# A change to a kernel

A Trainium2 kernel in Tile. Each change is traced through the code before it is run; then its result is given, and at the end why.

## The inputs

From the reference program:

~~~python
D_MODEL = 2048
BATCH = 1
SEQ = 256
DEPTH = 1
N_BRANCH = 3
NORM_EPS = 1e-6
POOL_WINDOWS = (2, 4, 8, 16)
POOL_GROUPS = 4
POOL_WIDTH = D_MODEL // 2
POOL_GROUP_DIM = POOL_WIDTH // POOL_GROUPS
SSM_INNER = D_MODEL
SSM_HEAD_DIM = 64
SSM_HEADS = SSM_INNER // SSM_HEAD_DIM
SSM_GROUPS = 4
SSM_HEADS_PER_GROUP = SSM_HEADS // SSM_GROUPS
SSM_STATE = 128
SSM_CONV = 4
SSM_CONV_DIM = SSM_INNER + 2 * SSM_GROUPS * SSM_STATE
SSM_CHUNK = 128
SC_WIDTH = D_MODEL // 2
SC_KERNEL = 3
IN_SPLITS = (POOL_WIDTH, POOL_WIDTH, SSM_INNER, SSM_CONV_DIM, SSM_HEADS, SC_WIDTH, SC_WIDTH, SC_WIDTH, SC_WIDTH, N_BRANCH * D_MODEL)
IN_PROJ_DIM = 2 * POOL_WIDTH + SSM_INNER + SSM_CONV_DIM + SSM_HEADS + 4 * SC_WIDTH + N_BRANCH * D_MODEL
kernel_name = 'hybrid_pool_ssd_shortconv_gated_merge'
_first_inputs = setup_inputs
_narrow_inputs = setup_inputs
~~~

The reference program's inputs, by name, type and shape:

~~~text
x: float32 [1, 256, 2048]
norm_w: float32 [1, 2048]
w_in: float32 [1, 2048, 17440]
b_gate: float32 [1, 6144]
pool_w: float32 [1, 4, 256, 256]
pool_scale: float32 [1, 1024]
ssm_conv_w: float32 [1, 4, 3072]
ssm_conv_b: float32 [1, 3072]
ssm_dt_bias: float32 [1, 32]
ssm_a_log: float32 [1, 32]
ssm_d: float32 [1, 32]
ssm_norm_w: float32 [1, 2048]
sc_conv_w: float32 [1, 3, 1024]
w_br_pool: float32 [1, 1024, 2048]
w_br_ssm: float32 [1, 2048, 2048]
w_br_conv: float32 [1, 1024, 2048]
w_out: float32 [1, 2048, 2048]
final_norm_w: float32 [2048]
~~~

## The kernel

This version passes the check below.

~~~python
from contextlib import ExitStack
import numpy as np
import concourse.bass as bass
import concourse.tile as tile
from concourse import mybir
from concourse._compat import with_exitstack
F32 = mybir.dt.float32
F32R = mybir.dt.float32r
AF = mybir.ActivationFunctionType
ALU = mybir.AluOpType
PSUM = bass.MemoryType.PSUM
P = 128
D = 2048
SEQ = 256
KT = D // P
WIN = (2, 4, 8, 16)
EPS = 1e-6
O_PU, O_PG, O_Z, O_XBC, O_DT = 0, 1024, 2048, 4096, 7168
O_CB, O_CC, O_CV, O_CG, O_GATE = 7200, 8224, 9248, 10272, 11296
IN_CHUNKS = (
    [("z", 0, [(O_DT, 32), (O_Z, 384)])]
    + [("z", i, [(O_Z + 384 + 416 * (i - 1), 416)]) for i in range(1, 5)]
    + [("xbc", j, [(O_XBC + 256 * j, 256)]) for j in (8, 9, 10, 11, 0, 1, 2, 3, 4, 5, 6, 7)]
    + [(s, j, [(o + 256 * j, 256)]) for s, o in (("pu", O_PU), ("pg", O_PG)) for j in range(4)]
    + [("gate", n, [(O_GATE + 512 * n, 512)]) for n in range(4)]
    + [(s, j, [(o + 256 * j, 256)]) for j in range(4) for s, o in (("cv", O_CV), ("cc", O_CC), ("cg", O_CG), ("cb", O_CB))]
    + [("gate", 4 * b + n, [(O_GATE + 2048 * b + 512 * n, 512)]) for b in (2, 1) for n in range(4)]
)
FIRST = (1, 1, 2, 2, 2, 2, 2, 2, 2)
OUT_CHUNKS = (512, 512, 512, 256, 256)
def pieces(n, kt):
    per = 1024 // n
    return (per,) * (kt // per)
def in_layout():
    where, off = {}, 0
    for c, (s, j, cols) in enumerate(IN_CHUNKS):
        n, k0, ps = sum(w for _, w in cols), 0, []
        for kts in FIRST if c == 0 else pieces(n, KT):
            ps.append((off, k0, kts))
            off += P * kts * n
            k0 += kts
        where[s, j] = (n, ps)
    return where, off
def chunk_layout(k, widths):
    res, off = [], 0
    for n in widths:
        k0, ps = 0, []
        for kts in pieces(n, k):
            ps.append((off, k0, kts))
            off += P * kts * n
            k0 += kts
        res.append((n, ps))
    return res
S_PS, S_CW, S_CB, S_SC = 0, 8, 104, 128
S_DTB, S_AL, S_D, S_INV, S_END = 152, 184, 216, 248, 312
C_ID, C_U, C_V, C_ONE, C_END = 0, 128, 256, 384, 512
@with_exitstack
def body(ctx, tc, x, xT, w_in, w_bp, w_bs, w_bc, w_o, pool_w, rows, smalls, consts, out):
    nc = tc.nc
    V, A, T, G = nc.vector, nc.scalar, nc.tensor, nc.gpsimd
    dma = nc.sync.dma_start
    one = ctx.enter_context(tc.tile_pool(name="one", bufs=1))
    wp = ctx.enter_context(tc.tile_pool(name="wp", bufs=3))
    g4 = ctx.enter_context(tc.tile_pool(name="g4", bufs=16))
    s2 = ctx.enter_context(tc.tile_pool(name="s2", bufs=2))
    pmm = ctx.enter_context(tc.tile_pool(name="pmm", bufs=4, space=PSUM))
    ptp = ctx.enter_context(tc.tile_pool(name="ptp", bufs=2, space=PSUM))
    pss = ctx.enter_context(tc.tile_pool(name="pss", bufs=2, space=PSUM))
    drm = ctx.enter_context(tc.tile_pool(name="drm", bufs=1, space=bass.MemoryType.DRAM))
    def g4t(name, shape=(P, 2, 512), dt=F32):
        return g4.tile(list(shape), dt, name=name, tag="g4")
    def s2t(name, bufs=2, dt=F32):
        return s2.tile([P, 512], dt, name=name, tag=name, bufs=bufs)
    def s1t(name, bufs=2):
        return s2.tile([P, SEQ], F32, name=name, tag=name, bufs=bufs)
    warm = s2t("sg")
    G.memset(warm, 0.0)
    wps = pss.tile([P, 512], F32, name="warm", tag="ss")
    for n in (512, 512, 256):
        T.matmul(wps[:, :n], warm[:, :P], warm[:, :n], start=True, stop=True)
    def load_split(src, off, kts, n, keep=False):
        raw = wp.tile([P, 1024], F32, name="raw", tag="raw", bufs=4)
        m = kts * n
        dma(out=raw[:, :m], in_=src[off:off + P * m].rearrange("(p m) -> p m", p=P))
        pool, th, tl = (g4, "g4", "g4") if keep else (wp, "wh", "wl")
        wh = pool.tile([P, 1024], F32R, name="wh", tag=th)
        wl = pool.tile([P, 1024], F32R, name="wl", tag=tl)
        with tc.high_priority(4000):
            A.activation(wh[:, :m], raw[:, :m], AF.Copy)
            V.tensor_tensor(out=wl[:, :m], in0=raw[:, :m], in1=wh[:, :m].bitcast(F32), op=ALU.subtract)
        return [w[:, :m].rearrange("p (k n) -> p k n", k=kts) for w in (wh, wl)]
    def pmm2():
        return [pmm.tile([P, 512], F32, name="acc", tag="acc") for _ in range(2)]
    def mm3(acc, hi, lo, wh, wl, n, first, last):
        T.matmul(acc[:, :n], hi, wh, start=first, stop=False)
        T.matmul(acc[:, :n], hi, wl, start=False, stop=False)
        T.matmul(acc[:, :n], lo, wh, start=False, stop=last)
    def tokens(src, n, ps, parts, kt, before=None):
        acc = pmm2()
        for off, k0, kts in ps:
            if before is not None:
                before(k0, kts)
            wh, wl = load_split(src, off, kts, n)
            for j in range(kts):
                hi, lo = parts(k0 + j)
                for t in range(2):
                    ts = slice(t * P, (t + 1) * P)
                    mm3(acc[t], hi[:, ts], lo[:, ts], wh[:, j], wl[:, j], n, k0 + j == 0, k0 + j == kt - 1)
        return acc
    def mmw(acc, wh, wl, hl, first, last):
        a, h = acc.rearrange("p (i s) -> p i s", i=2), hl.rearrange("p i s -> p (i s)")
        if not last:
            T.matmul(acc, wh, h, start=first, stop=False)
        T.matmul(a[:, 1], wl, hl[:, 0], start=False, stop=False)
        if last:
            T.matmul(acc, wh, h, start=False, stop=True)
    def channels(src, ps, hl, kt, acc):
        for off, k0, kts in ps:
            wh, wl = load_split(src, off, kts, SEQ)
            for j in range(kts):
                for b in range(2):
                    bs = slice(b * P, (b + 1) * P)
                    mmw(acc[b], wh[:, j, bs], wl[:, j, bs], hl[:, k0 + j], k0 + j == 0, k0 + j == kt - 1)
        return acc
    def whole(dst, acc):
        half = s1t("half", 2)
        A.copy(half, acc[:, SEQ:])
        V.tensor_tensor(out=dst, in0=acc[:, :SEQ], in1=half, op=ALU.add)
    where, _ = in_layout()
    xw = one.tile([P, KT + KT * SEQ], F32, name="xw", tag="yA")
    hl = one.tile([P, KT, 2, SEQ], F32R, name="hl", tag="hl")
    sqs = one.tile([P, SEQ], F32, name="sqs")
    def xk(k):
        return xw[:, KT + k * SEQ:KT + (k + 1) * SEQ]
    def load_h(k0, kts):
        a, b = KT + k0 * SEQ if k0 else 0, KT + (k0 + kts) * SEQ
        dma(out=xw[:, a:b], in_=xT[:, a:b])
        for k in range(k0, k0 + kts):
            A.activation(hl[:, k, 0], xk(k), AF.Copy, scale=xw[:, k:k + 1])
            V.scalar_tensor_tensor(out=hl[:, k, 1], in0=xk(k), scalar=xw[:, k:k + 1], in1=hl[:, k, 0].bitcast(F32), op0=ALU.mult, op1=ALU.subtract)
            if k == 0:
                A.activation(sqs, xk(k), AF.Square)
            else:
                sq = s1t("cin")
                A.activation(sq, xk(k), AF.Square)
                G.tensor_tensor(out=sqs, in0=sqs, in1=sq, op=ALU.add)
    def hparts(k):
        return hl[:, k, 0], hl[:, k, 1]
    def in_tokens(s, j, before=None):
        n, ps = where[s, j]
        return tokens(w_in, n, ps, hparts, KT, before)
    def in_channels(s, j):
        return channels(w_in, where[s, j][1], hl, KT, pmm2())
    zacc = [in_tokens("z", 0, load_h)]
    sm = one.tile([P, S_END], F32, name="sm")
    dma(out=sm, in_=smalls)
    cst = one.tile([P, C_END], F32, name="cst")
    dma(out=cst, in_=consts)
    ident, U, Vm, ones = (cst[:, c:c + P] for c in (C_ID, C_U, C_V, C_ONE))
    identr = one.tile([P, P], F32R, name="identr")
    V.tensor_copy(identr, ident)
    mhalf = one.tile([P, 1], F32, name="mhalf")
    G.memset(mhalf, -0.5)
    def rsqrt_mean(dst, ssum, n):
        V.tensor_scalar(dst, ssum, 1.0 / n, EPS, op0=ALU.mult, op1=ALU.add)
        G.tensor_tensor(out=dst, in0=dst, in1=mhalf.broadcast_to(list(dst.shape)), op=ALU.pow)
    rstd = one.tile([P, 2], F32, name="rstd")
    rrow = one.tile([P, SEQ], F32, name="rrow")
    ssq = pss.tile([P, 512], F32, name="ssq", tag="ss")
    for t in range(2):
        T.matmul(ssq[:, SEQ + t:SEQ + t + 1], sqs[:, t * P:(t + 1) * P], ones[:, :1], start=True, stop=True)
    rsqrt_mean(rstd, ssq[:, SEQ:SEQ + 2], D)
    for t in range(2):
        diag = s1t("sgc")
        V.tensor_scalar(diag[:, :P], ident, rstd[:, t:t + 1], None, op0=ALU.mult)
        T.matmul(ssq[:, t * P:(t + 1) * P], ones, diag[:, :P], start=True, stop=True)
    V.tensor_copy(rrow, ssq[:, :SEQ])
    zacc.append(in_tokens("z", 1))
    for k in range(KT):
        hk = s1t("ac")
        V.scalar_tensor_tensor(out=hk, in0=xk(k), scalar=xw[:, k:k + 1], in1=rrow, op0=ALU.mult, op1=ALU.mult)
        A.activation(hl[:, k, 0], hk, AF.Copy)
        V.tensor_tensor(out=hl[:, k, 1], in0=hk, in1=hl[:, k, 0].bitcast(F32), op=ALU.subtract)
    sz = [g4t(f"sz{g}") for g in range(4)]
    dtr = one.tile([P, 2, 32], F32, name="dtr")
    done = 0
    for i in range(5):
        acc = zacc[i] if i < 2 else in_tokens("z", i)
        skip, n = (32, 416) if i == 0 else (0, 416)
        for t in range(2):
            r = rstd[:, t:t + 1] if i < 2 else 1.0
            if i == 0:
                V.scalar_tensor_tensor(out=dtr[:, t], in0=acc[t][:, :32], scalar=r, in1=sm[:, S_DTB:S_DTB + 32], op0=ALU.mult, op1=ALU.add)
            sg = s2t("sg")
            A.activation(sg[:, :n - skip], acc[t][:, skip:n], AF.Sigmoid, scale=r)
            lo = done
            while lo < done + n - skip:
                hi = min(done + n - skip, (lo // 512 + 1) * 512)
                V.scalar_tensor_tensor(out=sz[lo // 512][:, t, lo % 512:lo % 512 + hi - lo], in0=acc[t][:, skip + lo - done:skip + hi - done], scalar=r, in1=sg[:, lo - done:hi - done], op0=ALU.mult, op1=ALU.mult)
                lo = hi
        done += n - skip
    e, u, q, dt, la = (one.tile([P, 2, 32], F32, name=f"dt_{k}") for k in ("e", "u", "q", "dt", "la"))
    V.scalar_tensor_tensor(out=e, in0=dtr, scalar=-1.0, in1=dtr, op0=ALU.mult, op1=ALU.min)
    A.activation(e, e, AF.Exp)
    ea = one.tile([P, 32], F32, name="ea")
    A.activation(ea, sm[:, S_AL:S_AL + 32], AF.Exp)
    V.tensor_scalar(u, e, 2.0, None, op0=ALU.add)
    V.reciprocal(u, u)
    V.tensor_tensor(out=e, in0=e, in1=u, op=ALU.mult)
    V.tensor_tensor(out=u, in0=e, in1=e, op=ALU.mult)
    V.tensor_scalar(q, u, 1.0 / 17.0, None, op0=ALU.mult)
    for m in (15, 13, 11, 9, 7, 5, 3):
        V.scalar_tensor_tensor(out=q, in0=q, scalar=1.0 / m, in1=u, op0=ALU.add, op1=ALU.mult)
    V.scalar_tensor_tensor(out=q, in0=q, scalar=1.0, in1=e, op0=ALU.add, op1=ALU.mult)
    V.tensor_scalar(u, dtr, 0.0, None, op0=ALU.max)
    V.scalar_tensor_tensor(out=dt, in0=q, scalar=2.0, in1=u, op0=ALU.mult, op1=ALU.add)
    for t in range(2):
        V.scalar_tensor_tensor(out=la[:, t], in0=dt[:, t], scalar=-1.0, in1=ea, op0=ALU.mult, op1=ALU.mult)
    cps = pss.tile([P, 2, P], F32, name="cps", tag="ss")
    for t in range(2):
        T.matmul(cps[:32, t], la[:, t], U, start=True, stop=True)
    cumT = one.tile([32, 2, P], F32, name="cumT")
    V.tensor_copy(cumT, cps[:32])
    cumd = drm.tile([2, 32, P], F32, name="cumd")
    dma(out=cumd.rearrange("t h l -> h t l"), in_=cumT)
    dps = pss.tile([P, 4, 32], F32, name="dps", tag="ss")
    for t in range(2):
        T.transpose(out=dps[:, t], in_=cumT[:, t], identity=ident[:32, :32])
    T.matmul(dps[:, 2], Vm, la[:, 0], start=True, stop=True)
    T.matmul(dps[:, 3], U, la[:, 1], start=True, stop=True)
    cum = one.tile([P, 2, 32], F32, name="cum")
    V.tensor_copy(cum, dps[:, :2])
    dec = one.tile([P, 2, 32], F32, name="dec")
    A.activation(dec, dps[:, 2:], AF.Exp)
    def conv(acc, xin, taps, bias):
        if bias is None:
            A.activation(acc, xin, AF.Copy, scale=taps[-1])
        else:
            A.activation(acc, xin, AF.Identity, scale=taps[-1], bias=bias)
        for back in range(1, len(taps)):
            V.scalar_tensor_tensor(out=acc[:, back:], in0=xin[:, :SEQ - back], scalar=taps[-1 - back], in1=acc[:, back:], op0=ALU.mult, op1=ALU.add)
    xs = [g4t(f"xs{g}") for g in range(4)]
    BT = g4t("BT", (P, 4, SEQ))
    CT = g4t("CT", (P, 4, SEQ))
    def xbc(j):
        acc = in_channels("xbc", j)
        tp = None if j >= 8 else ptp.tile([P, 2, 2, P], F32, name="tpx", tag="tp")
        for b in range(2):
            blk = 2 * j + b
            cin, ac, sg = s1t("cin"), s1t("ac"), s1t("sgc")
            whole(cin, acc[b])
            conv(ac, cin, [sm[:, S_CW + 4 * blk + i:S_CW + 4 * blk + i + 1] for i in range(4)], sm[:, S_CB + blk:S_CB + blk + 1])
            A.activation(sg, ac, AF.Sigmoid)
            o = s1t("xc") if j < 8 else (BT if j < 10 else CT)[:, blk % 4]
            V.tensor_tensor(out=o, in0=ac, in1=sg, op=ALU.mult)
            if j < 8:
                for t in range(2):
                    T.transpose(out=tp[:, t, b], in_=o[:, t * P:(t + 1) * P], identity=ident)
        if j < 8:
            c0 = 256 * (j % 2)
            A.copy(xs[j // 2][:, :, c0:c0 + 256], tp.rearrange("p t b c -> p t (b c)"))
    for j in (8, 9, 10, 11, 0, 1, 2, 3, 4, 5, 6, 7):
        xbc(j)
    def split_T(src, hiT, loT, t, nb=4):
        n = nb * P
        sh, sl = s2t("sh", 1, F32R), s2t("sl", 1, F32R)
        A.activation(sh[:, :n], src, AF.Copy)
        V.tensor_tensor(out=sl[:, :n], in0=src, in1=sh[:, :n].bitcast(F32), op=ALU.subtract)
        for part, dst, cp in ((sh, hiT, A.copy), (sl, loT, V.tensor_copy)):
            tp = ptp.tile([P, 512], F32, name="tp", tag="tp")
            for b in range(nb):
                T.transpose(out=tp[:, b * P:(b + 1) * P].bitcast(F32R), in_=part[:, b * P:(b + 1) * P], identity=identr)
            cp(dst[:, :, t * P:(t + 1) * P], tp[:, :n].rearrange("p (b s) -> p b s", b=nb))
    def heads(ap, t, h0, nh, w):
        return ap[:, t, h0:h0 + nh].unsqueeze(2).broadcast_to([P, nh, w])
    def by_head(ap):
        return ap.rearrange("p (h d) -> p h d", h=8)
    yTs = [None] * 4
    carry = {}
    def ssd(g, t):
        h0 = 8 * g
        if t == 0:
            cb = pss.tile([P, 512], F32, name="cb", tag="ss")
            T.matmul(cb[:, :SEQ], BT[:, g, :P], CT[:, g, :], start=True, stop=True)
            T.matmul(cb[:, SEQ:SEQ + P], BT[:, g, P:], CT[:, g, P:], start=True, stop=True)
            mcb = s2.tile([P, 3, P], F32, name="mcb", tag="mcb", bufs=1)
            V.tensor_tensor(out=mcb[:, 0], in0=cb[:, :P], in1=U, op=ALU.mult)
            V.tensor_tensor(out=mcb[:, 1], in0=cb[:, SEQ:SEQ + P], in1=U, op=ALU.mult)
            V.tensor_copy(mcb[:, 2], cb[:, P:SEQ])
            yTs[g] = (g4t("yh", (P, 4, SEQ), F32R), g4t("yl", (P, 4, SEQ), F32R))
            nw = s2t("nw", bufs=2)
            dma(out=nw, in_=rows[0:1, 512 * g:512 * (g + 1)].broadcast_to([P, 512]))
            xde = s2t("xde", 1)
            carry[g] = mcb, nw, xde
        mcb, nw, xde = carry[g]
        gm = s2.tile([P, 8, P], F32, name="gm", tag="gm", bufs=2)
        dma(out=gm, in_=cumd[t:t + 1, h0:h0 + 8].broadcast_to([P, 8, P]))
        for h in range(8):
            V.tensor_scalar(gm[:, h], gm[:, h], cum[:, t, h0 + h:h0 + h + 1], 0.0, op0=ALU.subtract, op1=ALU.min)
        A.activation(gm, gm, AF.Exp)
        V.tensor_tensor(out=gm, in0=gm, in1=mcb[:, t].unsqueeze(1).broadcast_to([P, 8, P]), op=ALU.mult)
        xg = by_head(xs[g][:, t])
        xd = s2t("xd", 1)
        V.tensor_tensor(out=by_head(xd), in0=xg, in1=heads(dt, t, h0, 8, 64), op=ALU.mult)
        yp = pss.tile([P, 512], F32, name="yp", tag="ss")
        for h in range(8):
            T.matmul(yp[:, 64 * h:64 * h + 64], gm[:, h], xd[:, 64 * h:64 * h + 64], start=True, stop=True)
        y = s2t("y", 1)
        V.tensor_tensor(out=by_head(y), in0=xg, in1=sm[:, S_D + h0:S_D + h0 + 8].unsqueeze(2).broadcast_to([P, 8, 64]), op=ALU.mult)
        V.tensor_tensor(out=y, in0=yp, in1=y, op=ALU.add)
        if t == 0:
            V.tensor_tensor(out=by_head(xde), in0=by_head(xd), in1=heads(dec, 0, h0, 8, 64), op=ALU.mult)
        else:
            yo = pss.tile([P, 512], F32, name="yo", tag="ss")
            T.matmul(yo, mcb[:, 2], xde, start=True, stop=True)
            yf = s2t("yf", bufs=1)
            V.tensor_tensor(out=by_head(yf), in0=by_head(yo), in1=heads(dec, 1, h0, 8, 64), op=ALU.mult)
            V.tensor_tensor(out=y, in0=y, in1=yf, op=ALU.add)
        V.tensor_tensor(out=y, in0=y, in1=sz[g][:, t], op=ALU.mult)
        sy = s2.tile([P, 1], F32, name="sy", tag="sy", bufs=4)
        jk = s2t("yf", bufs=1)
        A.activation(jk, y, AF.Square, accum_out=sy)
        rsqrt_mean(sy, sy, 512)
        V.scalar_tensor_tensor(out=y, in0=y, scalar=sy, in1=nw, op0=ALU.mult, op1=ALU.mult)
        split_T(y, *yTs[g], t)
    todo = [(g, t) for g in range(4) for t in range(2)]
    def some_ssd(n):
        for _ in range(n):
            if todo:
                ssd(*todo.pop(0))
    PAD = max(WIN)
    win = [one.tile([P, 2, PAD + SEQ], F32, name=f"win{i}") for i in range(3)]
    for w in win:
        G.memset(w[:, :, :PAD], 0.0)
    dhl = []
    for g, w in enumerate(WIN):
        acc = in_channels("pu", g)
        u0 = win[0]
        for b in range(2):
            whole(u0[:, b, PAD:], acc[b])
        s, back, i = u0, 1, 1
        while back < w:
            nxt = win[i]
            V.tensor_tensor(out=nxt[:, :, PAD:], in0=s[:, :, PAD:], in1=s[:, :, PAD - back:PAD + SEQ - back], op=ALU.add)
            s, back, i = nxt, 2 * back, 3 - i
        inv = sm[:, S_INV + 16 * g:S_INV + 16 * g + w].unsqueeze(1).broadcast_to([P, 2, w])
        dd = win[i][:, :, PAD:]
        V.tensor_tensor(out=dd[:, :, :w], in0=s[:, :, PAD:PAD + w], in1=inv, op=ALU.mult)
        V.tensor_tensor(out=dd[:, :, :w], in0=dd[:, :, :w], in1=u0[:, :, PAD:PAD + w], op=ALU.subtract)
        V.scalar_tensor_tensor(out=dd[:, :, w:], in0=s[:, :, PAD + w:], scalar=1.0 / w, in1=u0[:, :, PAD + w:], op0=ALU.mult, op1=ALU.subtract)
        dh = g4t("dhl", (P, 2, 2, SEQ), F32R)
        A.activation(dh[:, :, 0], dd, AF.Copy)
        V.tensor_tensor(out=dh[:, :, 1], in0=dd, in1=dh[:, :, 0].bitcast(F32), op=ALU.subtract)
        dhl.append(dh)
        some_ssd(1)
    def to_parts(yhl, k, y):
        A.activation(yhl[:, 0, k], y, AF.Copy)
        V.tensor_tensor(out=yhl[:, 1, k], in0=y, in1=yhl[:, 0, k].bitcast(F32), op=ALU.subtract)
    yp8 = one.tile([P, 2, 8, SEQ], F32R, name="yp8", tag="yA")
    for g in range(4):
        acc = in_channels("pg", g)
        yq = channels(pool_w, [(g * P * 512, 0, 2)], dhl[g], 2, [pss.tile([P, 512], F32, name="yq", tag="ss") for _ in range(2)])
        for b in range(2):
            k = 2 * g + b
            pg, sg, yv = s1t("cin"), s1t("sgc"), s1t("ac")
            whole(pg, acc[b])
            A.activation(sg, pg, AF.Sigmoid)
            V.tensor_tensor(out=pg, in0=pg, in1=sg, op=ALU.mult)
            whole(yv, yq[b])
            V.scalar_tensor_tensor(out=yv, in0=yv, scalar=sm[:, S_PS + k:S_PS + k + 1], in1=pg, op0=ALU.mult, op1=ALU.mult)
            to_parts(yp8, k, yv)
        some_ssd(1)
    mg = [None] * 4
    def gate(b, n, dst):
        acc = in_tokens("gate", 4 * b + n)
        br = s2t("nw", bufs=2)
        dma(out=br, in_=rows[2:3, 2048 * b + 512 * n:2048 * b + 512 * (n + 1)].broadcast_to([P, 512]))
        for t in range(2):
            V.tensor_tensor(out=dst[:, t], in0=acc[t], in1=br, op=ALU.add)
            A.activation(dst[:, t], dst[:, t], AF.Sigmoid)
    def project(src, n, kt, parts):
        w, ps = chunk_layout(kt, (512,) * 4)[n]
        return tokens(src, w, ps, parts, kt)
    for n in range(4):
        mg[n] = g4t(f"mg{n}")
        gate(0, n, mg[n])
        acc = project(w_bp, n, 8, lambda k: (yp8[:, 0, k], yp8[:, 1, k]))
        for t in range(2):
            V.tensor_tensor(out=mg[n][:, t], in0=acc[t], in1=mg[n][:, t], op=ALU.mult)
        some_ssd(1)
    some_ssd(8)
    yc8 = one.tile([P, 2, 8, SEQ], F32R, name="yc8", tag="yA")
    for j in range(4):
        vs = [s1t("cin"), s1t("cin")]
        for b, acc in enumerate(in_channels("cv", j)):
            whole(vs[b], acc)
        cs = [s1t("xc"), s1t("xc")]
        for b, acc in enumerate(in_channels("cc", j)):
            cp = s1t("sgc")
            whole(cp, acc)
            V.tensor_tensor(out=vs[b], in0=vs[b], in1=cp, op=ALU.mult)
            k = 2 * j + b
            conv(cs[b], vs[b], [sm[:, S_SC + 3 * k + i:S_SC + 3 * k + i + 1] for i in range(3)], None)
        for b, acc in enumerate(in_channels("cg", j)):
            gp, sg = s1t("ac"), s1t("sgc")
            whole(gp, acc)
            A.activation(sg, gp, AF.Sigmoid)
            V.tensor_tensor(out=gp, in0=gp, in1=sg, op=ALU.mult)
            V.tensor_tensor(out=cs[b], in0=cs[b], in1=gp, op=ALU.mult)
        for b, acc in enumerate(in_channels("cb", j)):
            bp = s1t("ac")
            whole(bp, acc)
            V.tensor_tensor(out=cs[b], in0=cs[b], in1=bp, op=ALU.mult)
            to_parts(yc8, 2 * j + b, cs[b])
    for n in range(4):
        sg = g4t("sg2")
        gate(2, n, sg)
        acc = project(w_bc, n, 8, lambda k: (yc8[:, 0, k], yc8[:, 1, k]))
        for t in range(2):
            V.tensor_tensor(out=sg[:, t], in0=acc[t], in1=sg[:, t], op=ALU.mult)
            V.tensor_tensor(out=mg[n][:, t], in0=mg[n][:, t], in1=sg[:, t], op=ALU.add)
    sgs = []
    for n in range(4):
        sgs.append(g4t(f"sgs{n}"))
        gate(1, n, sgs[n])
    mT = one.tile([P, 2, KT, SEQ], F32R, name="mT", tag="hl")
    for n in range(4):
        acc = project(w_bs, n, 16, lambda k: (yTs[k // 4][0][:, k % 4], yTs[k // 4][1][:, k % 4]))
        for t in range(2):
            V.tensor_tensor(out=sgs[n][:, t], in0=acc[t], in1=sgs[n][:, t], op=ALU.mult)
            V.tensor_tensor(out=mg[n][:, t], in0=mg[n][:, t], in1=sgs[n][:, t], op=ALU.add)
            split_T(mg[n][:, t], mT[:, 0, 4 * n:4 * n + 4], mT[:, 1, 4 * n:4 * n + 4], t)
    nch = len(OUT_CHUNKS)
    sso = one.tile([P, 2, nch], F32, name="sso")
    ss2 = one.tile([P, 2], F32, name="ss2")
    xo = [g4t(f"xo{i}", (P, 1024)) for i in range(4)]
    def xo_at(t, c0, n):
        return xo[2 * t + c0 // 1024][:, c0 % 1024:c0 % 1024 + n]
    def residual(acc, t, i, c0, n, xt, fr):
        o = xo_at(t, c0, n)
        V.tensor_tensor(out=o, in0=acc[:, :n], in1=xt[:, t, :n], op=ALU.add)
        jk = s2t("sg")
        A.activation(jk[:, :n], o, AF.Square, accum_out=sso[:, t, i:i + 1])
        if fr is not None:
            V.tensor_tensor(out=o, in0=o, in1=fr[:, :n], op=ALU.mult)
    def finish(t, fr, c_last):
        V.reduce_sum(out=ss2[:, t:t + 1], in_=sso[:, t, :], axis=mybir.AxisListType.X)
        rsqrt_mean(ss2[:, t:t + 1], ss2[:, t:t + 1], D)
        r = ss2[:, t:t + 1]
        for c0, n, eng in ((0, 512, 0), (512, 512, 1), (1024, 512, 0), (1536, c_last - 1536, 1)):
            o = xo_at(t, c0, n)
            if eng == 0:
                V.tensor_scalar(o, o, r, None, op0=ALU.mult)
            else:
                A.activation(o, o, AF.Copy, scale=r)
            if c0 < 1536:
                dma(out=out[t * P:(t + 1) * P, c0:c0 + n], in_=o)
        o = xo_at(t, c_last, D - c_last)
        V.scalar_tensor_tensor(out=o, in0=o, scalar=r, in1=fr[:, :D - c_last], op0=ALU.mult, op1=ALU.mult)
        dma(out=out[t * P:(t + 1) * P, 1536:], in_=xo_at(t, 1536, 512))
    c0 = 0
    for i, (n, ps) in enumerate(chunk_layout(KT, OUT_CHUNKS)):
        fr = s2t("nw", bufs=2)
        dma(out=fr[:, :n], in_=rows[3:4, c0:c0 + n].broadcast_to([P, n]))
        xt = g4t("xt")
        dma(out=xt[:, :, :n], in_=x.rearrange("(t p) d -> p t d", t=2)[:, :, c0:c0 + n])
        if i < nch - 1:
            acc = tokens(w_o, n, ps, lambda k: (mT[:, 0, k], mT[:, 1, k]), KT)
            for t in range(2):
                residual(acc[t], t, i, c0, n, xt, fr)
        else:
            acc = pmm2()
            ws = [load_split(w_o, off, kts, n, True) for off, _, kts in ps]
            for t in range(2):
                ts = slice(t * P, (t + 1) * P)
                for (wh, wl), (_, k0, kts) in zip(ws, ps):
                    for j in range(kts):
                        k = k0 + j
                        mm3(acc[t], mT[:, 0, k, ts], mT[:, 1, k, ts], wh[:, j], wl[:, j], n, k == 0, k == KT - 1)
                residual(acc[t], t, i, c0, n, xt, None)
                finish(t, fr, c0)
        c0 += n
def kernel(x, norm_w, w_in, b_gate, pool_w, pool_scale, ssm_conv_w, ssm_conv_b, ssm_dt_bias, ssm_a_log, ssm_d, ssm_norm_w, sc_conv_w, w_br_pool, w_br_ssm, w_br_conv, w_out, final_norm_w):
    import concourse.bacc as bacc
    from concourse.bass_utils import run_bass_kernel_spmd
    def chunks(w, widths):
        kt = w.shape[0] // P
        res, c0 = np.empty(w.size, np.float32), 0
        for n, ps in chunk_layout(kt, widths):
            for off, k0, kts in ps:
                res[off:off + P * kts * n] = w[k0 * P:(k0 + kts) * P, c0:c0 + n].reshape(kts, P, n).transpose(1, 0, 2).reshape(-1)
            c0 += n
        return res
    a = {k: np.asarray(v) for k, v in dict(x=x, norm_w=norm_w, w_in=w_in, b_gate=b_gate, pool_w=pool_w, pool_scale=pool_scale, ssm_conv_w=ssm_conv_w, ssm_conv_b=ssm_conv_b, ssm_dt_bias=ssm_dt_bias, ssm_a_log=ssm_a_log, ssm_d=ssm_d, ssm_norm_w=ssm_norm_w, sc_conv_w=sc_conv_w, w_br_pool=w_br_pool, w_br_ssm=w_br_ssm, w_br_conv=w_br_conv, w_out=w_out, final_norm_w=final_norm_w).items()}
    x2 = np.ascontiguousarray(a["x"][0])
    wi = a["w_in"][0]
    where, total = in_layout()
    flat = np.empty(total, np.float32)
    for s, j, cols in IN_CHUNKS:
        n, ps = where[s, j]
        w = np.concatenate([wi[:, c:c + m] for c, m in cols], axis=1).reshape(KT, P, n)
        for off, k0, kts in ps:
            flat[off:off + P * kts * n] = w[k0:k0 + kts].transpose(1, 0, 2).reshape(-1)
    def lanes(v, n):
        return v.reshape(n, P).T
    def same(v):
        return np.broadcast_to(v.reshape(1, -1), (P, v.size))
    inv = np.float32(1.0) / np.minimum(np.arange(1, 17)[None, :], np.array(WIN)[:, None]).astype(np.float32)
    smalls = np.concatenate(
        [
            lanes(a["pool_scale"][0], 8),
            a["ssm_conv_w"][0].reshape(4, 24, P).transpose(2, 1, 0).reshape(P, 96),
            lanes(a["ssm_conv_b"][0], 24),
            a["sc_conv_w"][0].reshape(3, 8, P).transpose(2, 1, 0).reshape(P, 24),
            same(a["ssm_dt_bias"][0]),
            same(a["ssm_a_log"][0]),
            same(a["ssm_d"][0]),
            same(inv),
        ],
        axis=1,
    )
    rows = np.zeros((4, 6144), np.float32)
    rows[0, :2048] = a["ssm_norm_w"][0]
    rows[1, :1024] = a["pool_scale"][0]
    rows[2] = a["b_gate"][0]
    rows[3, :2048] = a["final_norm_w"]
    k, l = np.arange(P)[:, None], np.arange(P)[None, :]
    consts = np.concatenate([np.eye(P), k <= l, k > l, np.ones((P, P))], axis=1).astype(np.float32)
    arrays = {
        "x_tok": x2,
        "x_chn": np.concatenate([lanes(a["norm_w"][0], KT), x2.T.reshape(KT, P, SEQ).transpose(1, 0, 2).reshape(P, KT * SEQ)], axis=1),
        "w_in_c": flat,
        "w_bp_c": chunks(a["w_br_pool"][0], (512,) * 4),
        "w_bs_c": chunks(a["w_br_ssm"][0], (512,) * 4),
        "w_bc_c": chunks(a["w_br_conv"][0], (512,) * 4),
        "w_o_c": chunks(a["w_out"][0], OUT_CHUNKS),
        "pool_w_c": np.ascontiguousarray(a["pool_w"][0].reshape(4, 2, P, 256).transpose(0, 2, 1, 3)).reshape(-1),
        "rows": rows,
        "smalls": np.ascontiguousarray(smalls),
        "consts": np.ascontiguousarray(consts),
    }
    nc = bacc.Bacc("TRN2", target_bir_lowering=False, num_devices=1)
    args = [nc.dram_tensor(n, v.shape, F32, kind="ExternalInput").ap() for n, v in arrays.items()]
    args.append(nc.dram_tensor("out", (SEQ, D), F32, kind="ExternalOutput").ap())
    with tile.TileContext(nc) as tc:
        body(tc, *args)
    r = run_bass_kernel_spmd(nc, [arrays], core_ids=[0])
    return r.results[0]["out"].reshape(1, SEQ, D)
~~~

## The check

Each version is built for the chip and then run in the instruction-level simulator with its race detector on. The run must end, and the outputs must be finite and agree with the reference within bounds. A version can fail by a data race, a semaphore race, a deadlock, NaN or inf, wrong values, a read of memory that it has not written, or a refusal by the build. The simulator fills memory that was never written with NaN and refuses most reads of bytes that still belong to an earlier tile. Tile gives a tile its slot at its first write; tiles of one tag take their slots in the order in which the code first writes them, while other ready work may be reordered; a deadlock over slots is found when the kernel is built. The race detector takes semaphore waits and drains, with what follows from them, as order. Queue order serves between TensorE's matmuls and transposes, except in the row-tile case below; on another engine it does not order a compute instruction's write after an earlier compute instruction's read, whatever the distance. It also counts as data races, when nothing orders them, two engines on one PSUM bank and 32-partition quadrant, reads included; two matmuls from different row tiles of one tiling mode into one bank and quadrant; and two Pool instructions in which different Q7 cores both read or both write the same 16 partitions, the cores being counted from each operand's start partition. A wait on an engine's compute instruction covers its earlier compute instructions. Most reads of SBUF or PSUM bytes last written under another tensor's name are refused, padding included.

## Change 1, to the kernel above

~~~diff
--- before.py
+++ after.py
@@ -157,8 +157,6 @@
     cst = one.tile([P, C_END], F32, name="cst")
     dma(out=cst, in_=consts)
     ident, U, Vm, ones = (cst[:, c:c + P] for c in (C_ID, C_U, C_V, C_ONE))
-    identr = one.tile([P, P], F32R, name="identr")
-    V.tensor_copy(identr, ident)
     mhalf = one.tile([P, 1], F32, name="mhalf")
     G.memset(mhalf, -0.5)
     def rsqrt_mean(dst, ssum, n):
@@ -242,35 +240,37 @@
     xs = [g4t(f"xs{g}") for g in range(4)]
     BT = g4t("BT", (P, 4, SEQ))
     CT = g4t("CT", (P, 4, SEQ))
-    def xbc(j):
+    def xbc(j, late):
         acc = in_channels("xbc", j)
-        tp = None if j >= 8 else ptp.tile([P, 2, 2, P], F32, name="tpx", tag="tp")
+        late()
+        outs = []
         for b in range(2):
             blk = 2 * j + b
             cin, ac, sg = s1t("cin"), s1t("ac"), s1t("sgc")
             whole(cin, acc[b])
             conv(ac, cin, [sm[:, S_CW + 4 * blk + i:S_CW + 4 * blk + i + 1] for i in range(4)], sm[:, S_CB + blk:S_CB + blk + 1])
             A.activation(sg, ac, AF.Sigmoid)
-            o = s1t("xc") if j < 8 else (BT if j < 10 else CT)[:, blk % 4]
+            o = s1t("xc", 3) if j < 8 else (BT if j < 10 else CT)[:, blk % 4]
             V.tensor_tensor(out=o, in0=ac, in1=sg, op=ALU.mult)
-            if j < 8:
+            outs.append(o)
+        def to_tokens():
+            tp = ptp.tile([P, 2, 2, P], F32, name="tpx", tag="tp")
+            for b in range(2):
                 for t in range(2):
-                    T.transpose(out=tp[:, t, b], in_=o[:, t * P:(t + 1) * P], identity=ident)
-        if j < 8:
+                    T.transpose(out=tp[:, t, b], in_=outs[b][:, t * P:(t + 1) * P], identity=ident)
             c0 = 256 * (j % 2)
             A.copy(xs[j // 2][:, :, c0:c0 + 256], tp.rearrange("p t b c -> p t (b c)"))
+        return to_tokens if j < 8 else lambda: None
+    late = lambda: None
     for j in (8, 9, 10, 11, 0, 1, 2, 3, 4, 5, 6, 7):
-        xbc(j)
-    def split_T(src, hiT, loT, t, nb=4):
-        n = nb * P
-        sh, sl = s2t("sh", 1, F32R), s2t("sl", 1, F32R)
-        A.activation(sh[:, :n], src, AF.Copy)
-        V.tensor_tensor(out=sl[:, :n], in0=src, in1=sh[:, :n].bitcast(F32), op=ALU.subtract)
-        for part, dst, cp in ((sh, hiT, A.copy), (sl, loT, V.tensor_copy)):
-            tp = ptp.tile([P, 512], F32, name="tp", tag="tp")
-            for b in range(nb):
-                T.transpose(out=tp[:, b * P:(b + 1) * P].bitcast(F32R), in_=part[:, b * P:(b + 1) * P], identity=identr)
-            cp(dst[:, :, t * P:(t + 1) * P], tp[:, :n].rearrange("p (b s) -> p b s", b=nb))
+        late = xbc(j, late)
+    def split_T(src, hiT, loT, t):
+        tp = ptp.tile([P, 4, P], F32, name="tp", tag="tp")
+        for b in range(4):
+            T.transpose(out=tp[:, b], in_=src[:, b * P:(b + 1) * P], identity=ident)
+        hi, lo = (d[:, :, t * P:(t + 1) * P] for d in (hiT, loT))
+        A.activation(hi, tp, AF.Copy)
+        V.tensor_tensor(out=lo, in0=tp, in1=hi.bitcast(F32), op=ALU.subtract)
     def heads(ap, t, h0, nh, w):
         return ap[:, t, h0:h0 + nh].unsqueeze(2).broadcast_to([P, nh, w])
     def by_head(ap):
@@ -300,13 +300,14 @@
         A.activation(gm, gm, AF.Exp)
         V.tensor_tensor(out=gm, in0=gm, in1=mcb[:, t].unsqueeze(1).broadcast_to([P, 8, P]), op=ALU.mult)
         xg = by_head(xs[g][:, t])
-        xd = s2t("xd", 1)
+        xd = s2t("xd")
         V.tensor_tensor(out=by_head(xd), in0=xg, in1=heads(dt, t, h0, 8, 64), op=ALU.mult)
+        y = s2t("y")
+        V.tensor_tensor(out=by_head(y), in0=xg, in1=sm[:, S_D + h0:S_D + h0 + 8].unsqueeze(2).broadcast_to([P, 8, 64]), op=ALU.mult)
+        yield
         yp = pss.tile([P, 512], F32, name="yp", tag="ss")
         for h in range(8):
             T.matmul(yp[:, 64 * h:64 * h + 64], gm[:, h], xd[:, 64 * h:64 * h + 64], start=True, stop=True)
-        y = s2t("y", 1)
-        V.tensor_tensor(out=by_head(y), in0=xg, in1=sm[:, S_D + h0:S_D + h0 + 8].unsqueeze(2).broadcast_to([P, 8, 64]), op=ALU.mult)
         V.tensor_tensor(out=y, in0=yp, in1=y, op=ALU.add)
         if t == 0:
             V.tensor_tensor(out=by_head(xde), in0=by_head(xd), in1=heads(dec, 0, h0, 8, 64), op=ALU.mult)
@@ -322,12 +323,16 @@
         A.activation(jk, y, AF.Square, accum_out=sy)
         rsqrt_mean(sy, sy, 512)
         V.scalar_tensor_tensor(out=y, in0=y, scalar=sy, in1=nw, op0=ALU.mult, op1=ALU.mult)
+        yield
         split_T(y, *yTs[g], t)
-    todo = [(g, t) for g in range(4) for t in range(2)]
-    def some_ssd(n):
-        for _ in range(n):
-            if todo:
-                ssd(*todo.pop(0))
+    todo = [ssd(g, t) for g in range(4) for t in range(2)]
+    begun = []
+    def step_ssd():
+        begun.extend(todo[:1])
+        del todo[:1]
+        for s in list(begun):
+            if next(s, begun) is begun:
+                begun.remove(s)
     PAD = max(WIN)
     win = [one.tile([P, 2, PAD + SEQ], F32, name=f"win{i}") for i in range(3)]
     for w in win:
@@ -352,7 +357,6 @@
         A.activation(dh[:, :, 0], dd, AF.Copy)
         V.tensor_tensor(out=dh[:, :, 1], in0=dd, in1=dh[:, :, 0].bitcast(F32), op=ALU.subtract)
         dhl.append(dh)
-        some_ssd(1)
     def to_parts(yhl, k, y):
         A.activation(yhl[:, 0, k], y, AF.Copy)
         V.tensor_tensor(out=yhl[:, 1, k], in0=y, in1=yhl[:, 0, k].bitcast(F32), op=ALU.subtract)
@@ -369,7 +373,6 @@
             whole(yv, yq[b])
             V.scalar_tensor_tensor(out=yv, in0=yv, scalar=sm[:, S_PS + k:S_PS + k + 1], in1=pg, op0=ALU.mult, op1=ALU.mult)
             to_parts(yp8, k, yv)
-        some_ssd(1)
     mg = [None] * 4
     def gate(b, n, dst):
         acc = in_tokens("gate", 4 * b + n)
@@ -384,17 +387,19 @@
     for n in range(4):
         mg[n] = g4t(f"mg{n}")
         gate(0, n, mg[n])
+        step_ssd()
         acc = project(w_bp, n, 8, lambda k: (yp8[:, 0, k], yp8[:, 1, k]))
         for t in range(2):
             V.tensor_tensor(out=mg[n][:, t], in0=acc[t], in1=mg[n][:, t], op=ALU.mult)
-        some_ssd(1)
-    some_ssd(8)
+        step_ssd()
+    step_ssd()
+    step_ssd()
     yc8 = one.tile([P, 2, 8, SEQ], F32R, name="yc8", tag="yA")
     for j in range(4):
         vs = [s1t("cin"), s1t("cin")]
         for b, acc in enumerate(in_channels("cv", j)):
             whole(vs[b], acc)
-        cs = [s1t("xc"), s1t("xc")]
+        cs = [s1t("xc", 3), s1t("xc", 3)]
         for b, acc in enumerate(in_channels("cc", j)):
             cp = s1t("sgc")
             whole(cp, acc)
@@ -424,12 +429,16 @@
         sgs.append(g4t(f"sgs{n}"))
         gate(1, n, sgs[n])
     mT = one.tile([P, 2, KT, SEQ], F32R, name="mT", tag="hl")
+    def merged(n):
+        for t in range(2):
+            split_T(mg[n][:, t], mT[:, 0, 4 * n:4 * n + 4], mT[:, 1, 4 * n:4 * n + 4], t)
     for n in range(4):
         acc = project(w_bs, n, 16, lambda k: (yTs[k // 4][0][:, k % 4], yTs[k // 4][1][:, k % 4]))
+        if n:
+            merged(n - 1)
         for t in range(2):
             V.tensor_tensor(out=sgs[n][:, t], in0=acc[t], in1=sgs[n][:, t], op=ALU.mult)
             V.tensor_tensor(out=mg[n][:, t], in0=mg[n][:, t], in1=sgs[n][:, t], op=ALU.add)
-            split_T(mg[n][:, t], mT[:, 0, 4 * n:4 * n + 4], mT[:, 1, 4 * n:4 * n + 4], t)
     nch = len(OUT_CHUNKS)
     sso = one.tile([P, 2, nch], F32, name="sso")
     ss2 = one.tile([P, 2], F32, name="ss2")
@@ -465,7 +474,8 @@
         xt = g4t("xt")
         dma(out=xt[:, :, :n], in_=x.rearrange("(t p) d -> p t d", t=2)[:, :, c0:c0 + n])
         if i < nch - 1:
-            acc = tokens(w_o, n, ps, lambda k: (mT[:, 0, k], mT[:, 1, k]), KT)
+            last = lambda k0, kts: merged(3) if i == 0 and k0 == 12 else None
+            acc = tokens(w_o, n, ps, lambda k: (mT[:, 0, k], mT[:, 1, k]), KT, last)
             for t in range(2):
                 residual(acc[t], t, i, c0, n, xt, fr)
         else:
~~~

### Trace

1. The diff, in order.
   - `identr` removed (tag identr, 512 bytes per partition).
   - `xbc(j, late)`: transposes and the copy into `xs` move into a returned closure; tag xc goes from 2 to 3 slots; `tpx` still uses tag tp in `ptp`.
   - `split_T`: fp32 transposes with `ident`, then hi and lo straight from PSUM; tags sh and sl disappear.
   - `ssd` becomes a generator with two yields; xd and y go to 2 slots.
   - `step_ssd` replaces `some_ssd`; calls leave the pu and pg loops, and ten are placed around the gate/w_bp loop.
   - `cs` uses xc with 3 slots.
   - `merged(n)`: final transposes into `mT` are deferred, the last through `before` of the first w_o chunk.

2. Is `identr` still read? Its only reader was the old `split_T`; the new one names `ident`, from `cst`, loaded before zacc[1]. Closed.

3. `xbc` by hand.
   - j=8: `late` is the empty lambda, and it returns another because `return to_tokens if j < 8 else lambda: None`. The same holds for 9, 10 and 11.
   - j=0: calls the empty one, writes two xc tiles, returns T0.
   - j=1: after `in_channels`, `late()` runs T0. It transposes outs of j=0 and copies into `xs[0][:, :, 0:256]`. Two new xc tiles follow, with T0's reads already issued in code, so 3 slots suffice.
   - j=4: runs T3, writing `xs[1][:, :, 256:512]`.
   - j=7, the last trip: `late()` runs T6, which writes `xs[3][:, :, 0:256]`. It returns T7, assigned by `late = xbc(j, late)`.
   Each closure has its own `outs` and `j`, so late binding does no harm.

4. Who calls T7? After the loop comes `def split_T`, then `heads`, `by_head`, `ssd`, `step_ssd`, and the window setup. The pu loop starts with the unchanged `acc = in_channels("pu", g)`; its only changed line is the removed `some_ssd(1)`. The pg loop, `gate`, `project` and the conv section contain no `late()`. The later name `last` is a different lambda calling `merged(3)`. T7 is therefore never run, and `A.copy(xs[j // 2][:, :, c0:c0 + 256], ...)` with j=7, c0=256 is never issued. `xs[3][:, :, 256:512]` has no writer.

5. Is that half read? In `ssd(3, 0)`, `xg = by_head(xs[g][:, t])` covers all 512 columns. `V.tensor_tensor(out=by_head(xd), in0=xg, in1=heads(dt, t, h0, 8, 64), op=ALU.mult)` reads columns 256:512, and so does the write of `y`. The read comes at step 6 of the schedule below.

6. What do those bytes hold? Tag g4 has 16 slots of 4096 bytes. First writes in code order: sz0..3, BT, CT, xs0..3, ten tiles. sz, BT, CT and xs all stay live until `ssd`, so no slot is reused before `xs[3]` gets its own, and no earlier g4 tile exists. The upper half of each t-row of that slot was never written by anything. It is a read of unwritten memory, and the fill there is NaN. It would flow through `xd`, `yp`, `y` and the square sum to the output if execution went on.

7. The generators. Eight are in `todo`, each needing three `next` calls. Calls to `step_ssd`: 2 × 4 + 2 = 10, numbered 0..9. Generator k starts at step k, does its middle at k+1 and `split_T` at k+2; generator 7 ends at step 9. `next(s, begun) is begun` is true only on exhaustion, since a yield gives None. All finish.

8. Do the single slots survive interleaving? `list(begun)` is oldest first. mcb (1 slot) of group g is last read by (g,1)'s middle in step 2g+2, before (g+1,0) starts in that step. xde is first written in step 2g+1, last read in 2g+2, rewritten in 2g+3. y(k) is last read by `split_T` in step k+2, ahead of y(k+2). xd(k) and gm(k) finish in step k+1, xde's read of xd included. nw: at g=0 the order is br0, nw0, br1, nw1; br0 and then nw0 are done with when needed. No slot cycle.

9. g4 pressure. The four dhl tiles end with the pg loop. At step 6, (2,0) writes its yh and yl: mg 4, yT 6, BT, CT, xs3, sz2, sz3 make 15. At step 8: mg 4, yT 8, sz3 make 13. Later mg 4, yT 8 and sgs 4 make 16, once the sg2 tiles are consumed. The first `xt` takes a finished sgs or yT slot and does not depend on `merged(3)`. Closed.

10. New `split_T` operands. Each transpose is [128,128] fp32 into one bank, `tp` being 4 × 128 × 4 = 2048 bytes. ScalarE reads `tp` and writes `hi`; VectorE reads one PSUM input plus SBUF `hi`. The Trainium skill's PSUM page makes two engines on one bank and quadrant a collision even for reads, but V needs `hi`, which A writes, so the two reads are ordered. Legal.

11. `merged`. OUT_CHUNKS[0]=512 gives pieces of 2, so k0 = 0, 2, ..., 14 and `k0 == 12` occurs once. `merged(3)` writes mT k 12..15 before the k=12 matmuls in code; k 0..11 come from merged(0..2), called at n=1, 2, 3. `mT` first takes tag hl after the last `in_tokens`. `tp` banks differ from the open `acc` banks.

12. Space is near the limit, so it is added up per partition. `one`: 16448 (yA) + 32768 (hl) + 15132 for the rest = 64348. `wp`: 16384 + 24576 = 40960. `g4`: 65536. `s2`: sg 4096, nw 4096, xde 2048, xd 4096, y 4096, yf 2048, mcb 1536, gm 8192, half, cin, ac and sgc 8192 together, xc 3072, sy 16, total 41488. Sum 212332; rounding the tiny tiles to 32 bytes adds roughly 200. The Trainium skill's SBUF page leaves about 208 KiB, 212992 bytes. It fits; net growth is 5120 − 4096 − 512 = 512 bytes.

13. Weighing. The pipeline, slots, `merged` and space all close. The one fault is certain on every schedule: T7 is dropped, and group 3's upper 256 channels in `xs[3]` are read by `ssd(3, 0)` without ever being written. The read itself is met before any NaN result, so the forecast is a read of never-written memory, with a report as NaN the close alternative.

Verdict before the run: it reads memory that it has not written, or goes out of bounds (chance of passing: 2 in 100).

### Result

The version read memory that it had not written, or went out of bounds.

~~~text
RuntimeError: Attempt to read data for sbuf tensor xs3_1082 (id: 198) accessed memory that's partially uninitialized
~~~

## Trying a fix

Steps 4 to 6 found it: the closure from `xbc(7, late)` is never called, so columns 256:512 of `xs[3]`, the message's `xs3_1082`, stay unwritten, hence "partially uninitialized". A repair must run that closure once before `ssd(3, 0)`; after the first "pu" projection it stays deferred.

~~~diff
--- before.py
+++ after.py
@@ -341,4 +341,6 @@
     for g, w in enumerate(WIN):
         acc = in_channels("pu", g)
+        if g == 0:
+            late()
         u0 = win[0]
         for b in range(2):
~~~

The call issues the four missing transposes and the copy into `xs[3]`, completing the tile long before step 6 of the generators. No tile of tag xc is written between j=7 and the call, `ptp` gains one short use, and `xs[3]` already owns its g4 slot, so neither space nor the slot counts grow. The stopped run never vouched for the interleaved generators, the new `split_T` or `merged(3)`; a hidden fault there is the remaining risk, though their orders close by hand. Chance of passing: 91 in 100.

The patched version passed the check.

The pass confirms the cause and, in the simulator, the whole change as patched; the patched version was not run on a chip. The patch cures the fault: the missing data is produced, still behind the first pu projection, and no part of the change is given up. A `late()` directly after the xbc loop would also produce it, but no projection would then stand in the code between the elementwise work of j=7 and those transposes.

## Why change 1 failed

The deciding rule is the checker's: most reads of memory never written are refused, VectorE's reads of `xs[3]` among them. The message does not name the reading instruction; the `xd` product of `ssd(3, 0)`, first in code order, is likely.

In the original kernel the copy stood inside `xbc` itself, so every j below 8 issued its own. A chip would be harmed too (not run): by the code, half of group 3's channels would enter the SSD branch as whatever bytes the slot held.

The trace in hindsight. The forecast before the run was right, and by the real cause. Step 4 decided it by searching for a caller of the closure returned at j=7 and finding none; step 5 found the full-width read in `ssd(3, 0)`. Recounted and confirmed: ten `step_ssd` calls for eight generators, 15, 13 and 16 live g4 tiles, and the space sum of 212332 bytes with net growth of 512. The message settles the doubt in step 13: the read was reported before any NaN reached an output. The patched version passed with the same generators, slots and `merged` calls, which supports the closings of the steps on those in the simulator only.

To carry over. When a loop is changed so that each trip runs work deferred by the trip before, check that the final returned closure is called after the loop and before the first reader of what it writes.
